# A change to a kernel

A Trainium2 kernel in Tile. Each change is traced through the code before it is run; then its result is given, and at the end why.

## The inputs

From the reference program:

~~~python
D_MODEL = 1024
BATCH = 1
SEQ = 512
DEPTH = 2
GRID_W = 64
N_HEADS = 16
HEAD_DIM = D_MODEL // N_HEADS
NA_ROWS = 8
NA_COLS = 16
NA_QCOLS = NA_COLS
NA_KCOLS = 2 * NA_COLS
GQA_KV_HEADS = 4
GQA_GROUP = N_HEADS // GQA_KV_HEADS
Q_BLOCK = 128
ROPE_THETA = 10000.0
ROPE_PAIRS = HEAD_DIM // 4
N_GROUPS = 4
EXPERTS_PER_GROUP = 8
N_EXPERTS = N_GROUPS * EXPERTS_PER_GROUP
TOP_K = 2
D_EXPERT = D_MODEL // 2
MOE_BLOCK = 128
N_MIXERS = 2
N_NA_LAYERS = (DEPTH + 1) // 2
N_GQA_LAYERS = DEPTH // 2
DEEPNORM_ALPHA = (2 * DEPTH) ** 0.25
DEEPNORM_BETA = (8 * DEPTH) ** -0.25
ADA_INIT = 0.2
LN_EPS = 1e-5
RMS_EPS = 1e-6
kernel_name = "hybrid_natten_gqa_hmoe_deepnorm"
_drawn_inputs = setup_inputs
def setup_inputs(seed: int = 0) -> dict:
    key = jax.random.key(seed)
    ks = jax.random.split(key, 20)
    f32 = jnp.float32
    D = D_MODEL
    inv = D ** -0.5
    kvd = GQA_KV_HEADS * HEAD_DIM
    def nrm(k, shape, scale):
        return jax.random.normal(k, shape, f32) * scale
    na_cols = jnp.concatenate([jnp.ones((2 * D,), f32), jnp.full((D,), DEEPNORM_BETA, f32)])
    gqa_cols = jnp.concatenate([jnp.ones((D + kvd,), f32), jnp.full((kvd,), DEEPNORM_BETA, f32)])
    return {
        "x": nrm(ks[0], (BATCH, SEQ, D), 1.0),
        "c": nrm(ks[1], (BATCH, D), 1.0),
        "ada_w": nrm(ks[2], (DEPTH, D, 6 * D), ADA_INIT * inv),
        "ada_b": nrm(ks[3], (DEPTH, 6 * D), 0.01),
        "ln_g": 1.0 + nrm(ks[4], (DEPTH, 2, D), 0.01),
        "ln_b": nrm(ks[5], (DEPTH, 2, D), 0.01),
        "na_w_qkv": nrm(ks[6], (N_NA_LAYERS, D, 3 * D), inv) * na_cols,
        "na_rpb": nrm(ks[7], (N_NA_LAYERS, N_HEADS, 2 * NA_ROWS - 1, 2 * NA_COLS - 1), 0.1),
        "na_w_o": nrm(ks[8], (N_NA_LAYERS, D, D), inv * DEEPNORM_BETA),
        "gqa_w_qkv": nrm(ks[9], (N_GQA_LAYERS, D, D + 2 * kvd), inv) * gqa_cols,
        "gqa_q_norm": 1.0 + nrm(ks[10], (N_GQA_LAYERS, HEAD_DIM), 0.01),
        "gqa_k_norm": 1.0 + nrm(ks[11], (N_GQA_LAYERS, HEAD_DIM), 0.01),
        "gqa_w_o": nrm(ks[12], (N_GQA_LAYERS, D, D), inv * DEEPNORM_BETA),
        "moe_w_group": nrm(ks[13], (DEPTH, D, N_GROUPS), inv),
        "moe_b_group": nrm(ks[14], (DEPTH, N_GROUPS), 0.01),
        "moe_w_expert": nrm(ks[15], (DEPTH, D, N_EXPERTS), inv),
        "moe_b_expert": nrm(ks[16], (DEPTH, N_EXPERTS), 0.01),
        "moe_w_gate": nrm(ks[17], (DEPTH, N_EXPERTS, D, D_EXPERT), inv),
        "moe_w_up": nrm(ks[18], (DEPTH, N_EXPERTS, D, D_EXPERT), inv),
        "moe_w_down": nrm(ks[19], (DEPTH, N_EXPERTS, D_EXPERT, D), (D_EXPERT ** -0.5) * DEEPNORM_BETA),
    }
def setup_inputs(seed=0):
    import zlib
    import numpy as np
    out = dict(_drawn_inputs(seed))
    spreads = {}
    factors = {'ada_b': 3.914,
     'na_rpb': 8.0,
     'gqa_q_norm': 26.347,
     'gqa_k_norm': 27.419,
     'moe_b_group': 6.971,
     'moe_b_expert': 6.032}
    for name, (base, spread) in spreads.items():
        noise = np.random.default_rng([zlib.crc32(name.encode()), seed]).standard_normal(out[name].shape)
        drawn = base * np.exp(spread * noise) if base else spread * noise
        out[name] = __import__('jax').numpy.asarray(drawn.astype(out[name].dtype))
    for name, factor in factors.items():
        out[name] = (out[name] * factor).astype(out[name].dtype)
    return out
~~~

## The kernel

This version passes the check below. Parts that the changes do not touch are left out, as marked.

~~~python
import numpy as np
from contextlib import ExitStack
import concourse.bass as bass
import concourse.tile as tile
from concourse import mybir
from concourse.bass import ds
F32 = mybir.dt.float32
F32R = mybir.dt.float32r
BF16 = mybir.dt.bfloat16
I32 = mybir.dt.int32
AF = mybir.ActivationFunctionType
OP = mybir.AluOpType
AX = mybir.AxisListType
PSUM = bass.MemoryType.PSUM
P = 128
D = 1024
S = 512
NT = S // P
KD = D // P
H = 16
HD = 64
E = 32
F = 512
CAP = 64
NITEM = 16
DEPTH = 2
ALPHA = (2 * DEPTH) ** 0.25
LN_EPS = 1e-5
RMS_EPS = 1e-6
BIG = 1.0e30
NWB = 5
# ... lines 32 to 39 stand in the diff
class Trunk:
    def __init__(self, ctx, tc, a, out, dbg=None):
        self.ctx, self.tc, self.nc, self.a, self.out = ctx, tc, tc.nc, a, out
        self.dbg = dbg or {}
        self.wl = []
        rest = [(0, j) for j in range(4, 12)] + [(1, j) for j in range(12)]
        take = lambda n: [rest.pop(0) for _ in range(n)]
        self.vada = [take(n) for n in VADA]
        self.qada = [take(n) for n in QADA]
        self.pada = rest
        self.wi = 0
        self.wt = {}
        self.wpos = {}
# ... lines 53 to 56 left out
    def plan(self):
        a, wl = self.a, self.wl
        def add(key, ap, dst=None):
# ... lines 60 to 74 left out
        for g in range(4):
            aq(g // 2, g % 2)
            aq(2 + g // 2, g % 2)
            if g == 0:
                for l in range(DEPTH):
                    direct(("adab", l), a["adab"][l], self.mod[l][0:NR])
# ... lines 81 to 87 left out
        for n, t in self.late:
            direct(n, bcast(a[n], [P, 36]) if n[:2] == "rb" else a[n], t)
# ... lines 90 to 173 left out
        u = pool.tile([P, n], F32, name=tag + "u", bufs=2)
        if n == 1:
            nc.vector.scalar_tensor_tensor(u, r, t, r, op0=OP.mult, op1=OP.mult)
        else:
            nc.vector.tensor_tensor(u, r, r, op=OP.mult)
            nc.vector.tensor_tensor(u, u, t, op=OP.mult)
        nc.vector.tensor_scalar(u, u, -0.5 * extra, 1.5 * extra, op0=OP.mult, op1=OP.add)
        out = r if out is None else out
        nc.vector.tensor_tensor(out, r, u, op=OP.mult)
        return out
    def mm(self, out, l, r, start, stop, **kw):
        self.nc.tensor.matmul(out, l, r, start=start, stop=stop, **kw)
    def tr(self, out, in_):
# ... lines 187 to 198 stand in the diff
        cst = ctx.enter_context(tc.tile_pool(name="cst", bufs=1))
        self.wpool = ctx.enter_context(tc.tile_pool(name="wp", bufs=NWB))
        ctx.enter_context(tc.manual_schedule(engines={mybir.EngineType.SP}))
        self.X = [cst.tile([P, D], F32, name=f"X{t}") for t in range(NT)]
        self.mod = [cst.tile([P, F], F32, name=f"mod{l}") for l in range(DEPTH)]
        self.col = [cst.tile([P, 4, KD], F32, name=f"col{l}") for l in range(DEPTH)]
        def const(name, *shape):
            return name, cst.tile([P, *shape], F32, name="c_" + name)
        self.early = [const("c", KD), const("ident", P), const("indc", NR)]
        self.late = [const("lnc", DEPTH, 4, KD), const("iota64", CAP), const("iom", E)]
        self.late += [const(f"rb{l}", 36) for l in range(DEPTH)] + [const(f"wr{l}", KD, 36) for l in range(DEPTH)]
# ... lines 210 to 215 stand in the diff
        for l in range(DEPTH):
            self.layer(l)
    def late_consts(self):
        nc, cst = self.nc, self.cst
        self.tri = cst.tile([P, P], BF16, name="trib")
        nc.gpsimd.memset(self.tri, 1.0)
        nc.gpsimd.affine_select(self.tri, self.tri, pattern=[[1, P]], compare_op=OP.is_gt, fill=0.0,
                                base=0, channel_multiplier=-1)
        self.ones = cst.tile([P, P], BF16, name="ones")
        nc.gpsimd.memset(self.ones, 1.0)
    def ada_cols(self, pool, mod, dst, js, tag):
        nc = self.nc
        pc = pool.tile([P, 4, NR], F32, name=tag)
        for i in range(4):
            self.mm(pc[:, i, :], mod[:, 128 * i:128 * i + 128], self.indc, True, True)
        for n, j, one in js:
            nc.vector.tensor_scalar(dst[:, n].rearrange("p (j i) -> p j i", j=2),
                                    pc[:, :, j:j + 2].rearrange("p i j -> p j i"), one, None, op0=OP.add)
    def row(self, ps, l, j):
        self.mm(ps, bcast(self.indc[:, j:j + 1], [P, P]), self.mod[l], True, True)
    def dve_ada(self, pool, pp, l, j, n=3):
# ... lines 237 to 242 left out
                if h == 0 and k == 0:
                    nc.vector.tensor_scalar(acc, w[:, k, :], s, None, op0=OP.mult)
                else:
                    nc.vector.scalar_tensor_tensor(acc, w[:, k, :], s, acc, op0=OP.mult, op1=OP.add)
        self.accs.append((j, acc))
        self.accl = l
        if len(self.accs) >= n or j == 11:
            self.flush(pp)
    def flush(self, pp):
        n, l = 32 * len(self.accs), self.accl
        if n:
            ps = pp.tile([P, F], F32, name="pt")
            for i, (j, acc) in enumerate(self.accs):
# ... lines 256 to 261 stand in the diff
        nc.vector.tensor_tensor(out_b, b, sc, op=OP.mult)
        nc.vector.tensor_tensor(out_b, out_b, sh, op=OP.add)
    def transp(self, k, pp, tag):
        ps = pp.tile([P, S], F32, name=tag, **({"bufs": 2} if tag == "pt" else {}))
        for t in range(NT):
            self.tr(ps[:, 128 * t:128 * t + 128], self.X[t][:, 128 * k:128 * k + 128])
        return ps
    def put_hT(self, k, ps, hH, hL, sc, sh, pool, act):
        nc = self.nc
        nc.scalar.activation(hH[:, k, :], ps, AF.Identity, scale=sc[:, k:k + 1], bias=sh[:, k:k + 1])
        f = pool.tile([P, S], F32, name="hf", bufs=2)
        if act:
            nc.scalar.activation(f, ps, AF.Identity, scale=sc[:, k:k + 1], bias=sh[:, k:k + 1])
        else:
            nc.vector.tensor_scalar(f, ps, sc[:, k:k + 1], sh[:, k:k + 1], op0=OP.mult, op1=OP.add)
        nc.vector.tensor_tensor(hL[:, k, :], f, hH[:, k, :].bitcast(F32), op=OP.subtract)
    def mixer0(self, oT, right):
# ... lines 279 to 282 left out
        with tc.tile_pool(reuse_waits="tile", name="v0", bufs=1) as vp:
            V = vp.tile([P, NT, D], F32, name="V")
            V6 = vp.tile([P, NT - 1, D], F32, name="V6")
            ht = tc.tile_pool(reuse_waits="tile", name="ht0", bufs=1, side="right")
            hp = ht.__enter__()
            hH = hp.tile([P, KD, S], F32R, name="hTH")
            hL = hp.tile([P, KD, S], F32R, name="hTL")
            with tc.tile_pool(reuse_waits="tile", name="m0", bufs=1) as pool, tc.tile_pool(reuse_waits="tile", name="m0p", bufs=1, space=PSUM) as pp:
                self.values(pool, pp, ad, hH, hL, V, V6)
            with tc.tile_pool(reuse_waits="tile", name="n0", bufs=1) as pool, tc.tile_pool(reuse_waits="tile", name="n0p", bufs=2, space=PSUM) as pp:
                def done():
                    self.flush(pp)
                    ht.__exit__(None, None, None)
# ... lines 296 to 302 stand in the diff
        self.nh, self.wh = self.slots(l, pool), pool
        hk = [(h, kh) for h in range(2) for kh in range(2)]
        w = [self.W(("wo", l, *z), True) for z in hk]
        wH, wL = {}, {}
        for z, x in zip(hk, w):
            wH[z] = pool.tile([P, 2048], F32R, name=f"w{self.nh}")
            wL[z] = self.W(("wl", l, *z), True)
            self.free.append(0)
            for k in range(4):
                c = slice(512 * k, 512 * k + 512)
                nc.scalar.activation(wH[z][:, c], x[:, c], AF.Copy)
                eng = nc.gpsimd if l or k % 2 else nc.vector
                eng.tensor_tensor(wL[z][:, c], x[:, c], wH[z][:, c].bitcast(F32), op=OP.subtract)
        return wH, wL
    def values(self, pool, pp, ad, hH, hL, V, V6):
# ... lines 318 to 320 left out
        self.Zo = self.cst.tile([P, 64], F32, name="Zo")
        nc.gpsimd.memset(self.Zo, 0.0)
        nc.gpsimd.memset(self.Zo[:, 32:33], 1.0)
        for l in range(DEPTH):
            nc.gpsimd.memset(self.mod[l], 0.0)
        csil = self.csil = self.cst.tile([P, KD], F32, name="csil")
# ... lines 327 to 334 left out
        def first(g):
# ... lines 336 to 338 left out
            for j in (j0, 2 + j0):
# ... lines 340 to 345 left out
                if j == j0:
                    for k in (2 * g, 2 * g + 1):
                        xT[k] = pool.tile([P, S], F32, name="xT", bufs=4)
                        px = self.transp(k, pp, "tx")
                        if k % 2:
                            nc.scalar.activation(xT[k], px, AF.Copy)
# ... lines 352 to 354 left out
            pc = pp.tile([P, 2, NR], F32, name="pt")
            for i in range(2):
                self.mm(pc[:, i, :], mo[:, 128 * i:128 * i + 128], self.indc, True, False)
                c0 = 256 * c + 128 * i
                self.mm(pc[:, i, :], self.mod[0][0:32, c0:c0 + 128], self.indc[0:32], False, True)
# ... lines 360 to 370 left out
        def halves(h, g):
# ... lines 372 to 374 left out
            return self.split(pool, wq["v"][:, x:x + 1024], [P, 1024], 4)
        first(0)
        first(1)
        whl = halves(0, 0)
        for h in range(2):
            acc = [pp.tile([P, S], F32, name="pj", bufs=4) for _ in range(NT)]
            for g in range(4):
                if h == 0 and 0 < g < 3:
                    first(g + 1)
                (wh, wl), whl = whl, halves(h + g // 3, (g + 1) % 4) if h + g < 4 else None
# ... lines 385 to 389 left out
            for t in range(NT):
                nc.vector.tensor_copy(V[:, t, c], acc[t])
                if t < NT - 1:
                    nc.scalar.activation(V6[0:64, t, c], acc[t][64:128], AF.Copy)
                if t:
                    nc.scalar.activation(V6[64:128, t - 1, c], acc[t][0:64], AF.Copy)
        for z in self.vada[0] + self.vada[1]:
            self.dve_ada(ad, pp, *z)
    def neighbours(self, pool, pp, ad, hH, hL, V, V6, oT, done):
        nc, a = self.nc, self.a
        wqk = {}
        def project(i):
            qk = []
            for n in range(2):
                if i % 2 == 0:
                    wqk[n] = self.W(("qk", n, i // 2)).rearrange("p (k n) -> p k n", k=KD)
                wh, wl = self.split(pool, wqk[n][:, :, 128 * (i % 2):128 * (i % 2) + 128], [P, 1024], 3)
                wh, wl = (z.rearrange("p (k n) -> p k n", k=KD) for z in (wh, wl))
                ps = pp.tile([P, S], F32, name="pj")
# ... lines 409 to 412 left out
                qk.append(pool.tile([P, S], F32, name=f"qk{n}", bufs=2))
                if n == 0:
                    nc.vector.tensor_scalar(qk[n], ps, HD ** -0.5, None, op0=OP.mult)
                else:
                    nc.scalar.activation(qk[n], ps, AF.Copy)
            return qk
        def attention(i, q, k):
# ... lines 420 to 422 left out
            for b in range(4):
# ... lines 424 to 429 left out
                pss = [pp.tile([P, 256], F32, name="ps", bufs=3) for _ in range(2)]
# ... lines 431 to 439 left out
                pt = pp.tile([P, 2, 2, P], F32, name="pt")
                for h in range(2):
                    for kt in range(2):
                        self.tr(pt[:, h, kt, :], pr[:, h, 128 * kt:128 * kt + 128])
                t = pool.tile([P, 2, 2, P], F32, name="pts", bufs=3)
                nc.scalar.activation(t, pt, AF.Copy)
                for kt in range(2):
                    for h in range(2):
                        hs = slice(128 * i + 64 * h, 128 * i + 64 * h + 64)
                        vv = (V[:, kt, hs], V6[:, kt, hs], V6[:, 1 + kt, hs], V[:, 2 + kt, hs])[b]
                        self.mm(po[64 * h:64 * h + 64, b, :], vv, t[:, h, kt, :], kt == 0, kt == 1)
            self.scaled(pool, pp, oT[i // 4][:, i % 4, :].rearrange("p (b q) -> p b q", b=4), po, rz)
        q, k = project(0)
        for i in range(8):
            if i == 7:
# ... lines 455 to 460 stand in the diff
                for z in self.qada[i]:
                    self.dve_ada(ad, pp, *z)
    def mixer1(self, st):
        nc, a, tc = self.nc, self.a, self.tc
        qv = st.enter_context(tc.tile_pool(reuse_waits="tile", name="qv1", bufs=1))
        kHL = [qv.tile([P, 4, S], F32R, name=n) for n in ("kHH", "kLL")]
        V = qv.tile([P, NT, 256], F32, name="V")
        qS = [qv.tile([P, NT, 4, P], F32R, name=f"qS{c}") for c in range(4)]
# ... lines 469 to 475 stand in the diff
                nc.gpsimd.tensor_tensor(rt[:, i], rt[:, i % 2], bcast(gn[:, i:i + 1, :], [P, NT, HD]), op=OP.mult)
            hH = pool.tile([P, KD, S], F32R, name="hTH")
            hL = pool.tile([P, KD, S], F32R, name="hTL")
# ... lines 479 to 485 stand in the diff
                wh, wl = whl[k // 4]
                c = slice(256 * (k % 4), 256 * (k % 4) + 256)
                for t in range(NT):
                    ts = slice(128 * t, 128 * t + 128)
                    po = acc[t].rearrange("p h d -> p (h d)")
                    self.mm(po, hH[:, k, ts], wh[:, c], k == 0, False)
                    self.mm(po, hH[:, k, ts], wl[:, c], False, False)
                    self.mm(po, hL[:, k, ts], wh[:, c], False, k == KD - 1)
            def proj(key):
                w = self.W(key)
                hl = [self.split(pool, w[:, 1024 * x:1024 * x + 1024], [P, 1024], 4) for x in range(2)]
                for t in range(NT):
                    ts = slice(128 * t, 128 * t + 128)
                    ps = pp.tile([P, 4, HD], F32, name="pj", bufs=4)
# ... lines 500 to 507 left out
            def rope(ps, t, which, ss):
                sq = pool.tile([P, 4, HD], F32, name="sq", bufs=1)
                nc.scalar.activation(sq, ps, AF.Square)
                nc.vector.tensor_reduce(ss[:, t, :], sq, axis=AX.X, op=OP.add)
                t1 = pool.tile([P, 4, HD], F32, name="t1", bufs=2)
                t2 = pool.tile([P, 4, HD], F32, name="t2", bufs=2)
                nc.vector.tensor_tensor(t1, ps, bcast(rt[:, 2 * which, t:t + 1, :], [P, 4, HD]), op=OP.mult)
                pv = ps.rearrange("p h (a f j) -> p h a f j", a=2, f=2)
                tv = t2.rearrange("p h (a f j) -> p h a f j", a=2, f=2)
                sv = rt[:, 2 * which + 1, t, :].rearrange("p (a f j) -> p a f j", a=2, f=2)
                for f in range(2):
                    nc.vector.tensor_tensor(tv[:, :, :, f, :], pv[:, :, :, 1 - f, :],
                                            bcast(sv[:, None, :, f, :], [P, 4, 2, 16]), op=OP.mult)
                return t1, t2
            def root(ss, extra, n, tag):
                v = pool.tile([P, n * 4], F32, name="v" + tag, bufs=2)
                nc.vector.tensor_scalar(v, ss, 1.0 / HD, None, op0=OP.mult)
                return self.rstd(pool, v, n * 4, RMS_EPS, extra, tag).rearrange("p (a b) -> p a b", a=n)
            ss = pool.tile([P, NT, 4], F32, name="ss", bufs=2)
# ... lines 527 to 552 stand in the diff
                    pg = pp.tile([P, F], F32, name="pg", bufs=1)
                    self.row(pg, 0, 16 + h)
                    pb = pp.tile([P, F], F32, name="pb", bufs=1)
                    self.row(pb, 0, 18 + h)
                for t in range(2 * (c % 2), 2 * (c % 2) + 2):
# ... lines 558 to 581 stand in the diff
                rz = pool.tile([P, 4, 2], F32, name="rz", bufs=3)
                for x in range(2):
                    c = 2 * i + x
                    pT = pool.tile([P, NT, 4, P], F32, name="PT", bufs=2)
                    PT.append(pT)
                    for j in range(4):
                        ps = pp.tile([P, S], F32, name="ps", bufs=3)
                        for n in range(2):
                            self.mm(ps, qS[c][:, t, j, :], kHL[n][:, c, :], n == 0, n == 1)
                        s = pool.tile([P, 1], F32, name="st", bufs=6)
                        nc.vector.tensor_reduce(s[:, 0:1], ps, axis=AX.X, op=OP.max, negate=True)
                        pr = pool.tile([P, S], F32, name="pr", bufs=4)
                        nc.scalar.activation(pr, ps, AF.Exp, bias=s[:, 0:1], accum_out=rz[:, j, x:x + 1])
                        pt = pp.tile([P, NT, P], F32, name="pt")
                        for kt in range(NT):
                            self.tr(pt[:, kt, :], pr[:, 128 * kt:128 * kt + 128])
                        if j % 2:
                            nc.vector.tensor_copy(pT[:, :, j, :], pt)
                        else:
                            nc.scalar.activation(pT[:, :, j, :], pt, AF.Copy)
# ... lines 602 to 608 left out
                nc.scalar.activation(oH, o, AF.Copy)
                nc.gpsimd.tensor_tensor(oL, o, oH.bitcast(F32), op=OP.subtract)
        return attention
    def scaled(self, pool, pp, dst, po, rz):
# ... lines 613 to 615 left out
        nc.vector.tensor_copy(e, bcast(rz[:, :, :, None], [P, 4, 2, 64]))
        pt = pp.tile([P, 4, P], F32, name="pt")
        for j in range(4):
            self.tr(pt[:, j, :], e[:, j].rearrange("p a b -> p (a b)"))
        r = pool.tile([P, 4, P], F32, name="rzb", bufs=1)
        nc.scalar.activation(r, pt, AF.Copy)
# ... lines 622 to 624 left out
    def layer(self, l):
        nc, a, tc, X = self.nc, self.a, self.tc, self.X
        st = ExitStack()
        with ExitStack() as xs:
            rs = ExitStack()
            def right(n, bufs=1, stack=xs):
                return stack.enter_context(tc.tile_pool(reuse_waits="tile", name=f"{n}{l}", bufs=bufs, side="right"))
            if l:
                attention = self.mixer1(st)
                wh = right("wh", 4)
            else:
                ot = right("ot", 2)
                no = self.slots(l, ot)
                oT = [ot.tile([P, 2048], F32, name=f"w{no}").rearrange("p (k n) -> p k n", k=4) for _ in range(2)]
                w = self.mixer0(oT, right)
            wk = right("wk", 1, rs)
            pp = rs.enter_context(tc.tile_pool(reuse_waits="tile", name=f"wkp{l}", bufs=2, space=PSUM))
            at = st.enter_context(tc.tile_pool(reuse_waits="tile", name=f"at{l}", bufs=1)) if l else None
            g1 = wk.tile([P, D], F32, name="g1")
            for h in range(2):
# ... lines 645 to 664 stand in the diff
                for h in range(2):
                    pw = pp.tile([P, F], F32, name="pw")
                    for k in range(KD):
                        wh, wl = (z[h, k // 4][:, 512 * (k % 4):512 * (k % 4) + 512] for z in w)
                        self.mm(pw, oH[:, k, :], wh, k == 0, False)
                        self.mm(pw, oH[:, k, :], wl, False, False)
                        self.mm(pw, oL[:, k, :], wh, False, k == KD - 1)
                    c = slice(512 * h, 512 * h + 512)
                    x = X[t][:, c]
                    nc.vector.tensor_tensor(y[:, c], pw, g1[:, c], op=OP.mult)
                    nc.vector.scalar_tensor_tensor(x, x, ALPHA, y[:, c], op0=OP.mult, op1=OP.add)
                hx = wk.tile([P, KD, P], F32, name="hx", bufs=1)
                for g in range(2):
                    pt = pp.tile([P, 4, P], F32, name="pt")
                    for k in range(4):
                        self.tr(pt[:, k, :], X[t][:, 512 * g + 128 * k:512 * g + 128 * k + 128])
                    nc.scalar.activation(hx[:, 4 * g:4 * g + 4, :], pt, AF.Copy)
                pl = pp.tile([P, 36], F32, name="pt")
                for k in range(KD):
                    self.mm(pl, hx[:, k, :], wr[:, k, :], k == 0, k == KD - 1)
                mv = wk.tile([P, 2], F32, name="mv", bufs=2)
                self.stats(wk, X[t], mv)
                nm = wk.tile([P, 1], F32, name="nm", bufs=2)
                nc.vector.tensor_scalar(nm, mv[:, 0:1], -1.0, None, op0=OP.mult)
                r = self.rstd(wk, mv[:, 1:2], 1, LN_EPS, 1.0, "ln")
                nc.vector.scalar_tensor_tensor(lg, cs, nm, pl, op0=OP.mult, op1=OP.add)
                nc.vector.scalar_tensor_tensor(lg, lg, r, rb, op0=OP.mult, op1=OP.add)
                nc.vector.tensor_scalar(X[t], X[t], mv[:, 0:1], r, op0=OP.subtract, op1=OP.mult)
# ... lines 693 to 699 left out
            for t in range(NT):
                oTs.append([wk.tile([P, KD, P], F32R, name=n, bufs=b) for n, b in (("oH", 2), ("oL", 1 + l))])
# ... lines 702 to 705 left out
                else:
                    for g in range(2):
                        oH, oL = (z[:, 4 * g:4 * g + 4] for z in oTs[t])
                        o = oT[g][:, :, 128 * t:128 * t + 128]
                        nc.scalar.activation(oH, o, AF.Copy)
                        nc.vector.tensor_tensor(oL, o, oH.bitcast(F32), op=OP.subtract)
                    if t == NT - 1:
                        self.free += [no] * 2
                if t:
                    project(t - 1, lg[:, t - 1, :], *oTs[t - 1])
                    if l == 0:
                        n = len(self.pada)
                        for z in self.pada[n * (t - 1) // 2:n * t // 2]:
                            self.dve_ada(wk, pp, *z)
            if l == 0:
                self.ada_cols(pp, self.mod[1], self.col[1], ((0, 2, 1.0), (1, 0, 0.0), (2, 8, 1.0), (3, 6, 0.0)), "pt")
            else:
                st.close()
                open_wy()
            with ys, tc.tile_pool(reuse_waits="tile", name=f"hp{l}", bufs=1) as hp:
                self.free += [self.nh, 0] * 4
                zH = [hp.tile([P, D], F32R, name=f"zH{t}") for t in range(NT)]
                zL = [hp.tile([P, D], F32R, name=f"zL{t}") for t in range(NT)]
# ... lines 729 to 741 stand in the diff
                    if t < NT - 1:
                        self.router(t, wk, pp, "pt", lg[:, t, :], rt)
                    nc.scalar.activation(zH[t], X[t], AF.Copy)
                    nc.vector.tensor_tensor(zL[t], X[t], zH[t].bitcast(F32), op=OP.subtract)
                rs.close()
                self.moe(l, zH, zL, G2, rt, lg3)
                self.close_x()
    def stats(self, pool, z, mv):
        nc = self.nc
        bs = pool.tile([P, 2, 6], F32, name="bs", bufs=2)
        for h in range(2):
            nc.vector.bn_stats(bs[:, h, :], z[:, 512 * h:512 * h + 512])
        nc.vector.bn_aggr(mv, bs.rearrange("p a b -> p (a b)"))
    def scales(self, pool, rt, t0, t1):
        r, mv = rt["rs"][:, :, t0:t1], rt["mv"][:, t0:t1, :]
        self.rstd(pool, mv[:, :, 1], t1 - t0, LN_EPS, 1.0, "ln", out=r[:, 0, :])
        self.nc.vector.scalar_tensor_tensor(r[:, 1, :], mv[:, :, 0], -1.0, r[:, 0, :], op0=OP.mult, op1=OP.mult)
    def router(self, t, pool, pp, tag, lg, rt):
        nc = self.nc
        tmp = pool.tile([P, 160], F32, name="r", bufs=2) if tag == "pt" else pool.tile([P, F], F32, name="h", bufs=1)
# ... lines 762 to 778 left out
        nc.vector.tensor_tensor(le.rearrange("p (g e) -> p g e", g=4), lg[:, 4:36].rearrange("p (g e) -> p g e", g=4),
                                bcast(og[:, :, None], [P, 4, 8]), op=OP.add)
# ... lines 781 to 805 left out
        nc.scalar.activation(gt[:, :, 0:2], gate, AF.Copy)
        nc.vector.tensor_tensor(gt[:, :, 2:4], gate, gt[:, :, 0:2].bitcast(F32), op=OP.subtract)
    def counts(self, pool, pp, rt):
# ... lines 809 to 818 left out
        tot = tmp[:, 8 * E:8 * E + 1]
        nc.vector.tensor_reduce(tot, rt["nb"], axis=AX.X, op=OP.add)
        nc.vector.tensor_copy(rt["tot"], tot)
    def overflow(self, l, zH, zL, G2, rt):
        nc, a, X, tc = self.nc, self.a, rt["XR"], self.tc
        rv = nc.values_load(rt["tot"][0:1, 0:1], min_val=0, max_val=NITEM)
        with tc.If(rv > 0), tc.tile_pool(reuse_waits="tile", name=f"ov{l}", bufs=1) as pool, tc.tile_pool(reuse_waits="tile", name=f"ovp{l}", bufs=1, space=PSUM) as pp:
# ... lines 826 to 832 left out
            nc.vector.tensor_tensor(off, sh[:, 1, 32:64], rt["nb"], op=OP.subtract)
            io, ic = self.iota64, self.iom
            nc.vector.tensor_scalar(off, off, 100.0, None, op0=OP.subtract)
            c1, c2, df = (pool.tile([P, NITEM, E], F32, name=f"c{i}") for i in range(3))
            nc.vector.tensor_tensor(df, bcast(ic[:, 0:NITEM, None], [P, NITEM, E]),
                                    bcast(off[:, None, :], [P, NITEM, E]), op=OP.subtract)
            nc.vector.tensor_scalar(c1, df, 0.0, None, op0=OP.is_ge)
            nc.vector.tensor_tensor(c2, df, bcast(rt["nb"][:, None, :], [P, NITEM, E]), op=OP.is_lt)
# ... lines 841 to 845 left out
            nc.vector.tensor_tensor(c2, c1, bcast(ic[:, None, :], [P, NITEM, E]), op=OP.mult)
            ef = pool.tile([P, NITEM], F32, name="ef")
            nc.vector.tensor_reduce(ef, c2, axis=AX.X, op=OP.add)
            ei = pool.tile([P, NITEM], I32, name="ei")
            nc.vector.tensor_scalar(ei, ef, 100.0, None, op0=OP.add)
            with tc.For_i(0, rv, 1) as it:
                es = nc.sync.value_load(ei[0:1, ds(it, 1)], min_val=0, max_val=E - 1)
                cs = pool.tile([P, E], F32, name="cs")
                nc.vector.tensor_copy(cs, c1[:, ds(it, 1), :].rearrange("p a e -> p (a e)"))
                so = pool.tile([P, 1], F32, name="so")
                nc.vector.tensor_copy(so, sub[:, ds(it, 1)])
                csb = bcast(cs[:, None, :], [P, NT, E])
# ... lines 858 to 862 left out
                nc.vector.tensor_scalar(pe, pe, so, None, op0=OP.subtract)
# ... lines 864 to 866 left out
                nc.vector.tensor_tensor(oh, bcast(io[:, None, :], [P, NT, CAP]),
                                        bcast(pe[:, :, None], [P, NT, CAP]), op=OP.is_equal)
# ... lines 869 to 875 left out
                for k in range(KD):
                    nc.vector.tensor_scalar(xT[:, k, :], pg[:, k, :], rt["A2"][:, 0, k:k + 1], rt["A2"][:, 1, k:k + 1],
# ... lines 878 to 910 left out
                pt = pp.tile([CAP, NT, P], F32, name="tp")
                for t in range(NT):
                    self.tr(pt[:, t, :], oh[:, t, :].bitcast(F32))
                ot = pool.tile([CAP, NT, P], F32, name="OTo")
                nc.vector.tensor_copy(ot, pt)
# ... lines 916 to 922 left out
            nc.scalar.activation(tick, X[0][:, 0:1], AF.Copy)
# ... lines 924 to 929 left out
    def moe(self, l, zH, zL, G2, rt, lg3):
        nc, a, X, tc = self.nc, self.a, self.X, self.tc
        NQ = E // 4
        with tc.tile_pool(reuse_waits="tile", name=f"mo{l}", bufs=2) as pool, tc.tile_pool(reuse_waits="tile", name=f"mop{l}", bufs=1, space=PSUM) as pp:
# ... lines 934 to 937 left out
            def mark(q, t0, t1):
                n, r = t1 - t0, slice(t0, t1)
                nc.vector.tensor_tensor(OH[q][:, r], bcast(self.iota64[:, None, None, :], [P, n, 4, CAP]),
                                        bcast(rt["pos"][:, r, 4 * q:4 * q + 4, None], [P, n, 4, CAP]), op=OP.is_equal)
# ... lines 942 to 963 left out
            def scaled(q, k, ps):
                s, b = rt["A2"][:, 0, k:k + 1], rt["A2"][:, 1, k:k + 1]
# ... lines 966 to 969 left out
            def gather(q):
                xT[q] = pool.tile([P, KD, 256], F32, name="xT", bufs=1)
                oh = OH[q].rearrange("p t e s -> p t (e s)")
                for kk in range(KD // 2):
                    ps = pp.tile([P, 2, 256], F32, name="gc", bufs=2)
                    for k2 in range(2):
                        k = 2 * kk + k2
# ... lines 977 to 980 left out
                    for k2 in range(2):
                        scaled(q, 2 * kk + k2, ps[:, k2, :])
            def slots(q):
                oh = OH[q].rearrange("p t e s -> p t (e s)")
                for i in range(2):
# ... lines 986 to 988 left out
                    for b in range(2):
# ... lines 990 to 996 left out
                        nc.scalar.activation(OT[j][:, 2 * b:2 * b + 2], ps[:, :, 1, :], AF.Copy)
# ... lines 998 to 1020 left out
            def expert_pair(j, fill, mid):
                q, o = j // 2, 128 * (j % 2)
                gu = []
                for n in range(2):
                    g = pp.tile([P, F], F32, name=f"gu{n}")
                    gu.append(g)
                    for kh in range(2):
                        w = [self.W(("gu", l, 2 * j + i, n, kh)).rearrange("p (k n) -> p k n", k=4) for i in range(2)]
                        for k in range(4):
                            kk = 4 * kh + k
                            for i in range(2):
                                self.mm(g[64 * i:64 * i + 64], xT[q][:, kk, o + 64 * i:o + 64 * i + 64], w[i][:, k, :],
                                        kk == 0, kk == KD - 1)
                            if n and kk % 2 and fill:
# ... lines 1035 to 1041 left out
                pt = pp.tile([P, 4, P], F32, name="tp", bufs=2)
                for f in range(4):
                    self.tr(pt[:, f, :], h[:, 128 * f:128 * f + 128])
                hx = pool.tile([P, F], F32, name="hx", bufs=1).rearrange("p (f s) -> p f s", f=4)
                nc.scalar.activation(hx, pt, AF.Copy)
# ... lines 1047 to 1052 left out
                for n, (f, x) in enumerate(order):
                    if j == 2 * NQ - 1 and n == 4:
                        seed(range(NSEED[0]))
# ... lines 1056 to 1060 left out
                for x in range(2):
# ... lines 1062 to 1064 left out
                    nc.scalar.activation(YH[j][:, c], y, AF.Copy)
                    nc.vector.tensor_tensor(YL[j][:, c], y, YH[j][:, c].bitcast(F32), op=OP.subtract)
            acc, units = {}, [(h, t) for h in range(2) for t in range(NT)]
            def seed(ns):
                for n in ns:
# ... lines 1070 to 1072 left out
                    if n < NSEED[1]:
                        ins = nc.tensor.matmul(acc[h, t], self.ident, X[t][:, 512 * h:512 * h + 512], start=True, stop=False)
                        if n < NSEED[0]:
                            tc.keep_in_program_order(ins)
            def rows():
                for n in range(2):
                    for h in range(2):
                        ps = pp.tile([P, F], F32, name="tp", bufs=2)
                        self.row(ps, l, 16 + 2 * n + h)
                        nc.scalar.activation(rt["out"][:, n, 512 * h:512 * h + 512], ps, AF.Copy)
# ... lines 1083 to 1108 left out
            seed(range(NSEED[0], 5))
            bs = pool.tile([P, NT, 2, 6], F32, name="bs", bufs=1)
            for n, (h, t) in enumerate(units):
# ... lines 1112 to 1114 left out
                for m, y in ((0, YH), (1, YL)):
                    self.mm(acc[h, t], OT[j][:, t, :], y[j][:, c], n >= NSEED[1] and m == 0, m == 1)
                xr = rt["XR"][t][:, c]
                if n < NSEED[1]:
                    nc.vector.bn_stats(bs[:, t, h, :], acc[h, t])
                    nc.scalar.activation(xr, acc[h, t], AF.Copy)
# ... lines 1121 to 1130 left out
    def finish(self, l, t, h, src, rt):
        nc = self.nc
        r, mu, nm = rt["rs"][:, 0, t:t + 1], rt["mv"][:, t, 0:1], rt["rs"][:, 1, t:t + 1]
        c = slice(512 * h, 512 * h + 512)
        x = self.X[t][:, c]
        if l == DEPTH - 1 or t % 2:
            nc.scalar.activation(x, src, AF.Identity, scale=r, bias=nm)
        else:
            nc.vector.tensor_scalar(x, src, mu, r, op0=OP.subtract, op1=OP.mult)
        if l == DEPTH - 1:
            eng = nc.gpsimd if (h, t) in GFIN else nc.vector
            eng.tensor_tensor(x, x, rt["out"][:, 0, c], op=OP.mult)
            eng.tensor_tensor(x, x, rt["out"][:, 1, c], op=OP.add)
# ... lines 1144 to 1147 left out
def _layout(i):
# ... lines 1149 to 1152 left out
    perm = (np.arange(S) % 8) * 64 + np.arange(S) // 8
# ... lines 1154 to 1160 left out
    o["lnc"] = c_(ln.reshape(DEPTH, 4, KD, P).transpose(3, 0, 1, 2))
# ... lines 1162 to 1165 left out
    rc = r0 // HD
# ... lines 1167 to 1172 left out
    swap = np.arange(HD).reshape(2, 2, 16)[:, ::-1].reshape(-1)
    gq, gk = g("gqa_q_norm")[0], g("gqa_k_norm")[0]
    o["gain"] = c_(np.stack([gq, gq[swap], gk, gk[swap]]))
    for l in range(DEPTH):
        wr = np.concatenate([g("moe_w_group")[l], g("moe_w_expert")[l]], 1)
        o[f"wr{l}"] = c_(wr.reshape(KD, P, 36).transpose(1, 0, 2))
        o[f"rb{l}"] = c_(np.concatenate([g("moe_b_group")[l], g("moe_b_expert")[l]])[None])
# ... lines 1180 to 1201 left out
    pos = np.stack([np.arange(S) % 8, np.arange(S) // 8], -1).astype(f)
    inv = (f(10000.0) ** (-np.arange(16, dtype=f) / f(16))).astype(f)
    ang = pos[:, :, None] * inv
    cs, sn = np.cos(ang), np.sin(ang)
    ct = np.stack([cs, cs], 2).reshape(S, HD)
    st = np.stack([-sn, sn], 2).reshape(S, HD)
    o["rope"] = c_(np.stack([ct, st]).reshape(2, NT, P, HD).transpose(2, 0, 1, 3).astype(f))
    return o
def kernel(**inputs):
# ... lines 1211 to 1215 left out
    aps = {k[3:]: nc.dram_tensor(k, v.shape, mybir.dt.from_np(v.dtype), kind="ExternalInput").ap()
# ... lines 1217 to 1221 left out
    got = np.asarray(r.results[0]["out_0"]).reshape(S, D)
    perm = (np.arange(S) % 8) * 64 + np.arange(S) // 8
    res = np.empty((1, S, D), np.float32)
    res[0, perm] = got
    return res
~~~

## The check

Each version is built for the chip and then run in the instruction-level simulator with its race detector on. The run must end, and the outputs must be finite and agree with the reference within bounds. A version can fail by a data race, a semaphore race, a deadlock, NaN or inf, wrong values, a read of memory that it has not written, or a refusal by the build. The simulator fills memory that was never written with NaN and refuses most reads of bytes that still belong to an earlier tile. Tile gives a tile its slot at its first write; tiles of one tag take their slots in the order in which the code first writes them, while other ready work may be reordered; a deadlock over slots is found when the kernel is built. The race detector takes semaphore waits and drains, with what follows from them, as order. Queue order serves between TensorE's matmuls and transposes, except in the row-tile case below; on another engine it does not order a compute instruction's write after an earlier compute instruction's read, whatever the distance. It also counts as data races, when nothing orders them, two engines on one PSUM bank and 32-partition quadrant, reads included; two matmuls from different row tiles of one tiling mode into one bank and quadrant; and two Pool instructions in which different Q7 cores both read or both write the same 16 partitions, the cores being counted from each operand's start partition. A wait on an engine's compute instruction covers its earlier compute instructions. Most reads of SBUF or PSUM bytes last written under another tensor's name are refused, padding included.

## Change 1, to the kernel above

~~~diff
--- before.py
+++ after.py
@@ -32,8 +32,10 @@
 NWY = (3, 4)
 NR = 20
 VADA = (1, 2)
-NSEED = (3, 6)
+NSEED = (2, 4)
 GFIN = ((0, 1), (0, 3), (1, 1))
+QPOST = 1
+RW0 = 5
 QADA = (2, 2, 2, 2, 2, 2, 2, 0)
 def bcast(ap, shape):
     return ap.to_broadcast(shape)
@@ -187,12 +189,12 @@
         self.nc.tensor.transpose(out, in_, self.ident)
     def act_table(self, name):
         self.tc.keep_in_program_order(self.nc.scalar.preload_act_table_set(name))
-    def split(self, pool, src, shape, bufs):
+    def split(self, pool, src, shape, bufs, eng=None):
         nc = self.nc
         h = pool.tile(list(shape), F32R, name="wh", bufs=bufs)
         lo = pool.tile(list(shape), F32R, name="wl", bufs=bufs)
         nc.scalar.activation(h, src, AF.Copy)
-        nc.gpsimd.tensor_tensor(lo, src, h.bitcast(F32), op=OP.subtract)
+        (eng or nc.gpsimd).tensor_tensor(lo, src, h.bitcast(F32), op=OP.subtract)
         return h, lo
     def run(self):
         tc, nc, ctx, a = self.tc, self.nc, self.ctx, self.a
@@ -210,6 +212,7 @@
         self.cT, self.ident, self.indc = (t for _, t in self.early)
         self.lnc, self.iota64, self.iom = (t for _, t in self.late[:3])
         self.rb, self.wr = [t for _, t in self.late[3:5]], [t for _, t in self.late[5:7]]
+        self.rw = [cst.tile([P, *z], F32, name=n) for n, *z in (("A2", 2, KD), ("rbs", 36), ("cs", 36))]
         self.plan()
         self.act_table("natural_log_exp_and_others")
         self.cst = cst
@@ -256,6 +259,19 @@
                 self.mm(ps[32 * i:32 * i + 32], self.Zo[:, 32 - j:64 - j], acc, True, True, tile_position=(0, 32 * i))
             self.nc.vector.tensor_tensor(self.mod[l][0:n], self.mod[l][0:n], ps[0:n], op=OP.add)
         self.accs = []
+    def router_weights(self, l, pp):
+        nc = self.nc
+        (A2, rb, cs), wr = self.rw, self.wr[l]
+        self.fold_cols(A2[:, 0], A2[:, 1], self.lnc[:, l, 0], self.lnc[:, l, 1], self.col[l][:, 2], self.col[l][:, 3])
+        ps = pp.tile([P, 36], F32, name="pt")
+        for k in range(KD):
+            self.mm(ps, bcast(A2[:, 1, k:k + 1], [P, P]), wr[:, k, :], k == 0, k == KD - 1)
+        nc.vector.tensor_tensor(rb, ps, self.rb[l], op=OP.add)
+        nc.vector.tensor_tensor(wr, wr, bcast(A2[:, 0, :, None], [P, KD, 36]), op=OP.mult)
+        ps = pp.tile([P, 36], F32, name="pt")
+        for k in range(KD):
+            self.mm(ps, bcast(self.Zo[:, 32:33], [P, P]), wr[:, k, :], k == 0, k == KD - 1)
+        nc.scalar.activation(cs, ps, AF.Copy)
     def fold_cols(self, out_s, out_b, g, b, sc, sh):
         nc = self.nc
         nc.vector.tensor_tensor(out_s, g, sc, op=OP.mult)
@@ -296,7 +312,6 @@
                     ads.close()
                 self.neighbours(pool, pp, ad, hH, hL, V, V6, oT, done)
                 w = self.split_wo(0, right("wh", 4))
-                self.ada_cols(pp, self.mod[0], self.col[0], ((2, 8, 1.0), (3, 6, 0.0)), "pt")
         return w
     def split_wo(self, l, pool):
         nc = self.nc
@@ -455,6 +470,9 @@
                 for z in self.qada[i]:
                     self.dve_ada(ad, pp, *z)
                 done()
+            if i == RW0:
+                self.ada_cols(pp, self.mod[0], self.col[0], ((2, 8, 1.0), (3, 6, 0.0)), "pt")
+                self.router_weights(0, pp)
             attention(i, q, k)
             if i < 7:
                 q, k = project(i + 1)
@@ -469,7 +487,7 @@
         with tc.tile_pool(reuse_waits="tile", name="m1", bufs=1) as pool, tc.tile_pool(reuse_waits="tile", name="m1p", bufs=2, space=PSUM) as pp:
             rt = pool.tile([P, 4, NT, HD], F32, name="rt")
             nc.gpsimd.dma_start(rt[:, 0:2], a["rope"])
-            gn = pool.tile([P, 4, HD], F32, name="gn")
+            gn = pool.tile([P, 4, HD], F32, name="kk", bufs=6)
             for i in range(4):
                 nc.gpsimd.dma_start(gn[:, i, :], bcast(a["gain"][i:i + 1], [P, HD]))
             for i in (2, 3, 0, 1):
@@ -479,7 +497,7 @@
             c1 = pool.tile([P, 2, KD], F32, name="c1")
             self.fold_cols(c1[:, 0], c1[:, 1], self.lnc[:, 0, 2], self.lnc[:, 0, 3], self.col[1][:, 0], self.col[1][:, 1])
             w = self.W(("kv", 0))
-            whl = [self.split(pool, w[:, 1024 * x:1024 * x + 1024], [P, 1024], 4) for x in range(2)]
+            whl = [self.split(pool, w[:, 1024 * x:1024 * x + 1024], [P, 1024], 4, (nc.vector, None)[x]) for x in range(2)]
             acc = [pp.tile([P, 4, HD], F32, name="pj", bufs=4) for t in range(NT)]
             for k in range(KD):
                 self.put_hT(k, self.transp(k, pp, "pt"), hH, hL, c1[:, 0], c1[:, 1], pool, True)
@@ -527,26 +545,41 @@
             kk = {}
             for t, ps in enumerate(acc):
                 t1, t2 = rope(ps, t, 1, ss)
-                kk[t] = pool.tile([P, 4, HD], F32, name="kk", bufs=4)
+                kk[t] = pool.tile([P, 4, HD], F32, name="kk", bufs=6)
                 nc.vector.tensor_tensor(kk[t], t1, t2, op=OP.add)
-            r = root(ss.rearrange("p a b -> p (a b)"), 1.0, NT, "rs")
-            for t in range(NT):
-                nc.vector.tensor_tensor(kk[t], kk[t], bcast(r[:, t, :, None], [P, 4, HD]), op=OP.mult)
-                kd = pool.tile([P, 2, 4, 2, HD], F32R, name="kd", bufs=1)
-                for d in range(2):
-                    nc.scalar.activation(kd[:, 0, :, d, :], kk[t], AF.Copy)
-                nc.vector.tensor_tensor(kd[:, 1, :, 0, :], kk[t], kd[:, 0, :, 0, :].bitcast(F32), op=OP.subtract)
-                nc.gpsimd.tensor_tensor(kd[:, 1, :, 1, :], kk[t], kd[:, 0, :, 1, :].bitcast(F32), op=OP.subtract)
-                for n in range(2):
+            def keys():
+                r = root(ss.rearrange("p a b -> p (a b)"), 1.0, NT, "rs")
+                for t in range(NT):
+                    nc.vector.tensor_tensor(kk[t], kk[t], bcast(r[:, t, :, None], [P, 4, HD]), op=OP.mult)
+                    kd = pool.tile([P, 2, 4, 2, HD], F32R, name="kd", bufs=1)
+                    for d in range(2):
+                        nc.scalar.activation(kd[:, 0, :, d, :], kk[t], AF.Copy)
+                    nc.vector.tensor_tensor(kd[:, 1, :, 0, :], kk[t], kd[:, 0, :, 0, :].bitcast(F32), op=OP.subtract)
+                    nc.gpsimd.tensor_tensor(kd[:, 1, :, 1, :], kk[t], kd[:, 0, :, 1, :].bitcast(F32), op=OP.subtract)
+                    for n in range(2):
+                        pt = pp.tile([P, 4, P], F32, name="pt")
+                        for h in range(4):
+                            self.tr(pt[:, h, :], kd[:, n, h].bitcast(F32))
+                        if n:
+                            nc.vector.tensor_copy(kHL[n][:, :, 128 * t:128 * t + 128], pt)
+                        else:
+                            nc.scalar.activation(kHL[n][:, :, 128 * t:128 * t + 128], pt, AF.Copy)
+            def queries(c, qq, ss):
+                if c < 3:
+                    r = root(ss.rearrange("p a b -> p (a b)"), HD ** -0.5, NT, "rs")
+                for t in range(NT):
+                    rr = r[:, t, :] if c < 3 else root(ss[:, t, :], HD ** -0.5, 1, "rt")[:, 0, :]
+                    nc.vector.tensor_tensor(qq[t], qq[t], bcast(rr[:, :, None], [P, 4, HD]), op=OP.mult)
+                    qd = pool.tile([P, S], F32R, name="hf", bufs=2).rearrange("p (h n d) -> p h n d", h=4, n=2)
+                    nc.scalar.activation(qd[:, :, 0, :], qq[t], AF.Copy)
+                    nc.vector.tensor_tensor(qd[:, :, 1, :], qq[t], qd[:, :, 0, :].bitcast(F32), op=OP.subtract)
                     pt = pp.tile([P, 4, P], F32, name="pt")
                     for h in range(4):
-                        self.tr(pt[:, h, :], kd[:, n, h].bitcast(F32))
-                    if n:
-                        nc.vector.tensor_copy(kHL[n][:, :, 128 * t:128 * t + 128], pt)
-                    else:
-                        nc.scalar.activation(kHL[n][:, :, 128 * t:128 * t + 128], pt, AF.Copy)
+                        self.tr(pt[:, h, :], qd[:, h].bitcast(F32))
+                    nc.scalar.activation(qS[c][:, t], pt, AF.Copy)
             for t, ps in proj(("kv", 1)):
                 nc.scalar.activation(V[:, t, :], ps, AF.Copy)
+            post = keys
             for c in range(4):
                 h = c // 2
                 if c % 2 == 0:
@@ -558,24 +591,16 @@
                     x = self.X[t][:, 512 * h:512 * h + 512]
                     nc.vector.tensor_tensor(x, x, pg, op=OP.mult)
                     nc.vector.tensor_tensor(x, x, pb, op=OP.add)
-                ss = pool.tile([P, NT, 4], F32, name="ss", bufs=2)
-                qq = {}
+                ss, qq = pool.tile([P, NT, 4], F32, name="ss", bufs=2), {}
                 for t, ps in proj(("q1", c)):
                     t1, t2 = rope(ps, t, 0, ss)
-                    qq[t] = pool.tile([P, 4, HD], F32, name="kk", bufs=4)
+                    qq[t] = pool.tile([P, 4, HD], F32, name="kk", bufs=6)
                     nc.vector.tensor_tensor(qq[t], t1, t2, op=OP.add)
-                if c < 3:
-                    r = root(ss.rearrange("p a b -> p (a b)"), HD ** -0.5, NT, "rs")
-                for t in range(NT):
-                    rr = r[:, t, :] if c < 3 else root(ss[:, t, :], HD ** -0.5, 1, "rt")[:, 0, :]
-                    nc.vector.tensor_tensor(qq[t], qq[t], bcast(rr[:, :, None], [P, 4, HD]), op=OP.mult)
-                    qd = pool.tile([P, 4, 2, HD], F32R, name="qd", bufs=2)
-                    nc.scalar.activation(qd[:, :, 0, :], qq[t], AF.Copy)
-                    nc.vector.tensor_tensor(qd[:, :, 1, :], qq[t], qd[:, :, 0, :].bitcast(F32), op=OP.subtract)
-                    pt = pp.tile([P, 4, P], F32, name="pt")
-                    for h in range(4):
-                        self.tr(pt[:, h, :], qd[:, h].bitcast(F32))
-                    nc.scalar.activation(qS[c][:, t], pt, AF.Copy)
+                    if t == QPOST:
+                        post()
+                post = lambda c=c, qq=qq, ss=ss: queries(c, qq, ss)
+            self.router_weights(1, pp)
+            post()
         def attention(t, pool, pp, oT):
             for i in range(2):
                 PT = []
@@ -645,20 +670,7 @@
                 ps = pp.tile([P, F], F32, name="pw")
                 self.row(ps, l, 4 + h)
                 nc.vector.tensor_scalar(g1[:, 512 * h:512 * h + 512], ps, 1.0, None, op0=OP.add)
-            A2 = wk.tile([P, 2, KD], F32, name="A2")
-            self.fold_cols(A2[:, 0], A2[:, 1], self.lnc[:, l, 0], self.lnc[:, l, 1], self.col[l][:, 2], self.col[l][:, 3])
-            wr = wk.tile([P, KD, 36], F32, name="wrs")
-            nc.vector.tensor_tensor(wr, self.wr[l], bcast(A2[:, 0, :, None], [P, KD, 36]), op=OP.mult)
-            rb = wk.tile([P, 36], F32, name="rbs")
-            ps = pp.tile([P, 36], F32, name="pt")
-            for k in range(KD):
-                self.mm(ps, bcast(A2[:, 1, k:k + 1], [P, P]), self.wr[l][:, k, :], k == 0, k == KD - 1)
-            nc.vector.tensor_tensor(rb, ps, self.rb[l], op=OP.add)
-            cs = wk.tile([P, 36], F32, name="cs")
-            ps = pp.tile([P, 36], F32, name="pt")
-            for k in range(KD):
-                self.mm(ps, bcast(self.Zo[:, 32:33], [P, P]), wr[:, k, :], k == 0, k == KD - 1)
-            nc.scalar.activation(cs, ps, AF.Copy)
+            (A2, rb, cs), wr = self.rw, self.wr[l]
             lg = wk.tile([P, NT, 36], F32, name="lg")
             def project(t, lg, oH, oL):
                 y = wk.tile([P, D], F32, name="hx", bufs=1)
@@ -729,13 +741,12 @@
                 G2 = hp.tile([P, D], F32, name="G2")
                 rt = {"pos": hp.tile([P, NT, E], F32, name="pos"), "gate": hp.tile([P, NT, E], F32, name="gate"),
                       "cnt": hp.tile([P, E], F32, name="cnt"), "nb": hp.tile([P, E], F32, name="nb"),
-                      "tot": hp.tile([P, 1], I32, name="tot"), "A2": hp.tile([P, 2, KD], F32, name="A2x"),
+                      "tot": hp.tile([P, 1], I32, name="tot"), "A2": A2,
                       "mv": hp.tile([P, NT, 2], F32, name="mvx"), "rs": hp.tile([P, 2, NT], F32, name="rsx"), "M": hp.tile([P, NT, E], BF16, name="Mb"), "gt": hp.tile([P, 3 * P], F32R, name="gt")}
                 if l == DEPTH - 1:
                     rt["out"] = hp.tile([P, 2, D], F32, name="rows")
                 nc.scalar.activation(rt["gt"][:, 2 * P:], self.ident, AF.Copy)
                 lg3 = hp.tile([P, 36], F32, name="lg3")
-                nc.vector.tensor_copy(rt["A2"], A2)
                 for t in range(NT):
                     if t == 0:
                         project(NT - 1, lg3, *oTs[NT - 1])
~~~

### Trace

1. The diff, hunk by hunk.
- Constants: `NSEED` (3, 6) to (2, 4); new `QPOST = 1`, `RW0 = 5`.
- `split` gains `eng` for the subtraction.
- `run`: three cst tiles `A2` [P,2,8], `rbs` and `cs` [P,36], held in `self.rw`.
- New `router_weights(l, pp)`: two "pt" PSUM tiles, and `self.wr[l]` scaled in place.
- `mixer0`: `ada_cols` for columns 2 and 3 of layer 0 removed.
- `neighbours`: that `ada_cols` and `router_weights(0, pp)` run at i == 5.
- `mixer1`: `gn` joins tag "kk", now bufs=6; the first kv split runs on VectorE.
- Key finishing becomes `keys()`, query finishing becomes `queries(c, qq, ss)`; both are called late through `post`. Tag "qd" becomes "hf".
- `layer`: the local A2, wrs, rbs, cs block is replaced by `self.rw` and `self.wr[l]`.
- `rt["A2"]` becomes A2 itself; the copy into A2x goes.

2. `NSEED = (2, 4)`. `seed(range(NSEED[0]))` gives n = 0, 1; `seed(range(NSEED[0], 5))` gives 2, 3, 4. The identity matmul starts the group for n < 4. The final loop has `n >= NSEED[1] and m == 0` as start: n = 3 false (seeded), n = 4 true (not seeded). Both sides agree at 3 and 4. The branch for n >= NSEED[1] is partly left out, so the trace says no more about it.

3. `router_weights`. `fold_cols` writes A2[:,0] and A2[:,1]; the first chain reads raw `wr` with A2[:,1] over k = 0..7, start at 0, stop at 7. Then `wr` is multiplied in place at identical addresses, and the second chain reads the scaled `wr`. The in-place write follows eight TensorE reads of the same named tile, so Tile records the write-after-read. Operands: VectorE reads one PSUM input (`ps`) with SBUF `self.rb[l]`; ScalarE evacuates the second. All legal. The old code had used the unscaled `self.wr[l]` for rb, and the new order keeps that.

4. Are the columns ready at i == 5 in layer 0? `ada_cols` reads `self.mod[0]` rows for j 8, 9, 6 and 7, the rows being added by `flush`. `rest` starts with (0,4)..(0,11). `vada` takes 1 + 2: (0,4), (0,5), (0,6). `qada` takes 2 each: i = 0 gets (0,7), (0,8); i = 1 (0,9), (0,10); i = 2 (0,11), (1,0). `dve_ada` flushes at j == 11, so rows 6 to 9 land by i = 2 if that loop calls qada[i] each trip; the guard is in left-out lines, but trip 5 is later than 2 under the printed structure. That closes it as far as the print allows.

5. A2, rb and cs are shared by both layers. Layer 1's `router_weights(1, pp)` sits after layer 0's MoE, whose `scaled` reads `rt["A2"]`; the same cst tile is rewritten, so dependencies on that tile order it. `overflow` also reads `rt["A2"]`, within layer 0. Names and writers match.

6. Tag "kk", bufs=6. First writes in code order: gn, kk[0..3], then qq[0], qq[1] of c = 0 before `post()`. That is seven tiles for six slots; the seventh takes gn's slot, whose last reader is the gain multiplication into rt, long before. At `post()` six are live. Then qq[2] and qq[3] take kk[0] and kk[1], released by keys. For c = 1, qq[0..1] take kk[2..3] while the four of c = 0 live: six again. No slot cycle.

7. Tag "hf", [P,S] F32 in `put_hT` and F32R in `queries`, both 2 KiB, bufs=2. The rearrange to (h n d) with h=4, n=2 gives d=64. The last hf reads in `put_hT` precede. Closed.

8. What does `keys()` read when it is called? Its body is
`r = root(ss.rearrange("p a b -> p (a b)"), 1.0, NT, "rs")`
and the signature is `def keys():`, with no default for `ss`. So `ss` is a free variable of `mixer1`, looked up at the call. `queries`, by contrast, gets it by `lambda c=c, qq=qq, ss=ss`.
The first `ss = pool.tile([P, NT, 4], F32, name="ss", bufs=2)` is the one that `rope(ps, t, 1, ss)` fills for the keys. `post = keys` does not call it. Then at c = 0,
`ss, qq = pool.tile([P, NT, 4], F32, name="ss", bufs=2), {}`
rebinds the same `mixer1` name.

9. By hand, c = 0. t = 0: `rope(ps, 0, 0, ss)` writes ss[:,0,:] of the second tile. t = 1: it writes ss[:,1,:]; `t == QPOST` holds, and `post()` is `keys()`. Inside, `ss` is the second tile. `root` issues `nc.vector.tensor_scalar(v, ss, 1.0 / HD, None, op0=OP.mult)` over n*4 = 16 columns. Columns 0..7 have a writer; columns 8..15 (t = 2, 3) are written only by ropes traced after `post()` returns. Does anything close it? No memset of ss is printed, the rope of t = 2 comes later in the program, and Tile tracks that write as a write after this read, not a producer. `kk` is bound once, so only `ss` is caught.

10. What lies in those bytes? The second "ss" tile takes the tag's second slot, in pool m1; no earlier ss tile occupied that slot. So they are either never written, or bytes of an earlier pool's tile under another name. Either way the read is of bytes the tile does not own by a write. Even without refusal, the keys would be normalised by query sums of squares. The read occurs on every schedule.

11. Remaining places. The split with `nc.vector` reads two SBUF inputs, both starting at partition 0. `router_weights(1, pp)` precedes the last `post()`, and its "pt" tiles are consumed at once. `queries` takes c, qq and ss by value, so c = 3's `root(ss[:, t, :], ...)` is right.

12. Forecast: no other definite fault stands above step 9. The first failure is VectorE's read of ss columns 8..15 with no prior write, in layer 1's mixer; NaN downstream or wrong keys would come only after that read.

Verdict before the run: it reads memory that it has not written, or goes out of bounds (chance of passing: 3 in 100).

### Result

The version read memory that it had not written, or went out of bounds.

~~~text
RuntimeError: Attempt to read data for sbuf tensor ss_6677 (id: 878) accessed memory that's potentially conflicting with
  - w1_5695 (line 161, 
~~~

## Trying a fix

Steps 8 to 10 found this: `ss_6677` is the second "ss" tile, read before columns 8 to 15 are written, over bytes still last written as `w1_5695` (line 161; the message is cut there). The repair binds the keys' own `ss` when `keys` is defined.

~~~diff
--- before.py
+++ after.py
@@ -548,5 +548,5 @@
                 kk[t] = pool.tile([P, 4, HD], F32, name="kk", bufs=6)
                 nc.vector.tensor_tensor(kk[t], t1, t2, op=OP.add)
-            def keys():
+            def keys(ss=ss):
                 r = root(ss.rearrange("p a b -> p (a b)"), 1.0, NT, "rs")
                 for t in range(NT):
~~~

The default is taken before the loop over c rebinds `ss`, so `root` reads the tile whose 16 columns the four key ropes wrote. That tile now lives until `keys()` runs at c = 0, t = 1; the third "ss" tile, first written at c = 1, reuses its slot afterwards, so two slots suffice. `kk` is bound once and `queries` takes its values by default. What remains is a fault in left-out lines that this one hid, or a slot cycle. Chance of passing: 87 in 100.

The patched version passed the check.

The run confirms that the early binding of `ss` ends the refused read in the simulator, and that no fault it hid now fails the check; the patched version was not run on a chip. The patch cures the fault: `root` gets the key sums that four ropes wrote. It keeps the delayed `keys()` and gives up nothing. That the refused read was of the second "ss" tile is drawn from the code; the passing run bears it out.

## Why change 1 failed

The deciding rule is the check's: most reads of bytes last written under another tile's name are refused, VectorE's read of `ss` here among them. Python's late lookup of a free variable brings the code under it. Before the change `root` ran at once, ahead of the rebinding of `ss`, so the lookup could find only the key sums. A chip would be harmed, by the code: keys normalised by query sums and stale bytes (not run).

The trace in hindsight. The forecast was right. Steps 8 and 9 decided it, and step 10's second branch, "bytes of an earlier pool's tile under another name", is the one the message shows.

Step 10's "the keys would be normalised by query sums of squares" is true only of t = 0 and 1: for t = 2 and 3 the sums come from columns 8 to 15, which hold stale bytes at that read.

Step 4 is false in "the guard is in left-out lines": both guards are printed, `if i == 7:` in the kernel and `if i < 7:` in the diff's context, so the loop over `self.qada[i]` runs on every trip and the step's conclusion stands. Step 2 left its last branch open; the patched version keeps it unchanged, so its pass settles it for the simulator. The trace named no second fault.

To carry over. When inline code becomes a function called later, check each free variable for a rebinding between definition and call, and count which parts of the newly bound tile are written by then.
